# A change to a kernel

A Trainium2 kernel in Tile. Each change is traced through the code before it is run; then its result is given, and at the end why.

## The inputs

From the reference program:

~~~python
D_MODEL = 1024
BATCH = 1
SEQ = 512
DEPTH = 1
DEC_BATCH = 1
DEC_SEQ = 2048
PAST_LEN = 128
N_HEADS = 8
QK_NOPE = 64
QK_ROPE = 32
V_DIM = 64
Q_RANK = 256
KV_RANK = 128
ATTN_W = N_HEADS * V_DIM
Q_BLOCK = 128
ROPE_THETA = 10000.0
SSM_W = D_MODEL // 2
SSM_GROUP = 16
SSM_GROUPS = SSM_W // SSM_GROUP
SSM_STATE = 64
N_DIR = 2
DT_MIN = 1e-3
DT_MAX = 1e-1
IN_W = Q_RANK + KV_RANK + QK_ROPE + SSM_W
MIX_W = ATTN_W + SSM_W
D_FF = 4 * D_MODEL
EPS = 1e-6
kernel_name = "hymba_s5_mla_encoder"
_first_inputs = setup_inputs
_narrow_inputs = setup_inputs
~~~

The reference program's inputs, by name, type and shape:

~~~text
x_prompt: float32 [1, 512, 1024]
x_sample: float32 [1, 2048, 1024]
norm1_g: float32 [1, 1024]
w_in: float32 [1, 1024, 928]
q_norm_g: float32 [1, 256]
w_uq: float32 [1, 256, 768]
kv_norm_g: float32 [1, 128]
w_ukv: float32 [1, 128, 1024]
lam_re: float32 [1, 2, 32, 64]
lam_im: float32 [1, 2, 32, 64]
log_dt: float32 [1, 2, 32]
b_re: float32 [1, 2, 32, 64, 16]
b_im: float32 [1, 2, 32, 64, 16]
c_re: float32 [1, 2, 32, 16, 64]
c_im: float32 [1, 2, 32, 16, 64]
d_skip: float32 [1, 512]
w_glu: float32 [1, 512, 512]
b_glu: float32 [1, 512]
attn_out_g: float32 [1, 512]
ssm_out_g: float32 [1, 512]
w_out: float32 [1, 1024, 1024]
norm2_g: float32 [1, 1024]
w_mlp1: float32 [1, 1024, 4096]
w_mlp2: float32 [1, 4096, 1024]
final_g: float32 [1024]
~~~

## The kernel

This version passes the check below. Parts that the changes do not touch are left out, as marked.

~~~python
from contextlib import ExitStack
import numpy as np
import concourse.bass as bass
import concourse.tile as tile
from concourse import mybir
F32 = mybir.dt.float32
F32R = mybir.dt.float32r
AF = mybir.ActivationFunctionType
ALU = mybir.AluOpType
AX = mybir.AxisListType
PSUM = bass.MemoryType.PSUM
D = 1024
TP, TS = 512, 2048
T = TP + TS
NB = T // 512
H = 8
G = 32
EPS = 1e-6
SCALE = 1.0 / float(np.sqrt(96.0))
NJ = 322
FF = 4096
NG = 2
ENG = mybir.EngineType
ATT_COST = 1.2
PRE_COST = 1.28
WAIT = 3
DVE_SUM = (2, 4)
POOL_X = ()
GLU_AT = 20
MX = 3
HB = 10
SSM_COST = 8.5
R_COST = 5.2
Q_COST = 1.0
MANUAL = (ENG.PE, ENG.Activation, ENG.DVE, ENG.Pool, ENG.SP)
def order(n):
    return np.arange(n).reshape(n // 8, 8).T.reshape(-1)
def result(gen):
    while True:
        try:
            next(gen)
        except StopIteration as e:
            return e.value
class Weights:
    DMA, HI, LO = 6, 4, 3
    def __init__(self, build, pool, raw_pool, srcs):
        self.build, self.pool, self.raw_pool, self.srcs = build, pool, raw_pool, srcs
        self.raw, self.tiles = {}, {}
        self.n = [0, 0, 0]
        self.clock = self.used = 0
    def load(self, upto):
        while self.n[0] < min(upto, len(self.srcs)):
            raw = self.raw_pool.tile([128, 4, 128], F32, tag="wr", name="wr")
            self.build.dma(raw, self.srcs[self.n[0]][0])
            self.raw[self.n[0]] = raw
            self.n[0] += 1
    def cast(self, upto):
        while self.n[1] < min(upto, len(self.srcs)):
            i = self.n[1]
            self.load(i + 1)
            wh = self.pool.tile([128, 4, 128], F32R, tag="wh", name="wh")
            wl = self.pool.tile([128, 4, 128], F32R, tag="wl", name="wl")
            self.build.hi(wh, self.raw[i])
            self.tiles[i] = (wh, wl)
            self.n[1] += 1
    def rest(self, upto):
        while self.n[2] < min(upto, len(self.srcs)):
            i = self.n[2]
            self.cast(i + 1)
            wh, wl = self.tiles[i]
            self.build.lo(wl, self.raw.pop(i), wh, self.srcs[i][1])
            self.n[2] += 1
    def tick(self):
        c = self.clock
        if c % 1 == 0:
            self.rest(int(c) + self.LO)
        else:
            self.cast(int(c) + self.HI)
            self.load(int(c) + self.DMA)
        self.clock += 0.5
    def take(self):
        self.rest(self.used + 1)
        self.used += 1
        return self.tiles.pop(self.used - 1)
class Build:
    def __init__(self, tc, ins, outs):
        self.tc, self.nc, self.i, self.o = tc, tc.nc, ins, outs
    def dma(self, out, in_):
        self.nc.sync.dma_start(out=out, in_=in_)
    def hi(self, out, in_, **kw):
        self.nc.scalar.activation(out, in_, AF.Copy, **kw)
    def lo(self, out, in_, hi, eng=None):
        (eng or self.nc.vector).tensor_tensor(out, in_, hi.bitcast(F32), ALU.subtract)
    def mm3(self, ps, wh, wl, xh, xl, start=True, stop=True):
        mm = self.nc.tensor.matmul
        mm(ps, wh, xh, start=start, stop=False)
        mm(ps, wh, xl, start=False, stop=False)
        mm(ps, wl, xh, start=False, stop=stop)
    def pool(self, es, side, name, bufs, psum=False):
        kw = {"space": PSUM} if psum else {}
        return es.enter_context(self.tc.tile_pool(name=name, bufs=bufs, side=side, **kw))
    def constants(self, pool):
        nc = self.nc
        self.ones = pool.tile([128, 128], F32, name="ones")
        nc.vector.memset(self.ones, 1.0)
        self.ident = pool.tile([128, 128], F32, name="ident")
        self.dma(self.ident, self.i["ident"])
        self.mhalf = pool.tile([128, 1], F32, name="mhalf")
        nc.vector.memset(self.mhalf, -0.5)
        self.gains = pool.tile([128, 36], F32, name="gains")
# ... lines 111 to 114 left out
    def rstd(self, sq, dim, ps_pool, sp, ptag):
        nc = self.nc
        n = sq.shape[-1] // 128
        st = ps_pool.tile([128, n], F32, tag=ptag, name="stat")
        for j in range(n):
            nc.tensor.matmul(st[:, j:j + 1], sq[:, 128 * j:128 * j + 128], self.ones[:, 0:1], start=True, stop=True)
        c = sp.tile([128, n], F32, tag="stcol", name="stcol")
        nc.vector.tensor_scalar(c, st, 1.0 / dim, EPS, ALU.mult, ALU.add)
        yield
        nc.gpsimd.tensor_tensor(c, c, self.mhalf[:, 0:1].to_broadcast([128, n]), ALU.pow)
        yield
        yield
        r = ps_pool.tile([128, 128 * n], F32, tag=ptag, name="rstd")
        for j in range(n):
            nc.tensor.matmul(r[:, 128 * j:128 * j + 128], c[:, j:j + 1].to_broadcast([128, 128]), self.ident,
                             start=True, stop=True)
        return r
    def load_w(self, pool, raw_pool, name, nk, cols, step, gains=None):
        wh = pool.tile([128, nk, cols], F32R, name=name + "h")
        wl = pool.tile([128, nk, cols], F32R, name=name + "l")
        for k in range(0, nk, step):
            raw = raw_pool.tile([128, step, cols], F32, tag="wraw", name="wraw")
            self.dma(raw, self.i[name][:, k:k + step])
            if gains is None:
                self.hi(wh[:, k:k + step], raw)
                self.lo(wl[:, k:k + step], raw, wh[:, k:k + step])
                continue
            for j in range(step):
                g = gains[:, k + j:k + j + 1]
                self.hi(wh[:, k + j], raw[:, j], scale=g)
                self.nc.vector.scalar_tensor_tensor(wl[:, k + j], raw[:, j], g, wh[:, k + j].bitcast(F32),
                                                    ALU.mult, ALU.subtract)
        return wh, wl
    def ssum(self, x, n, sp, tag):
        nc = self.nc
        w = x.shape[-1]
        sq = sp.tile([128, n, w], F32, tag=tag, name=tag)
        for k in range(n):
            nc.scalar.activation(sq[:, k], x[:, k], AF.Square)
        m = n
        while m > 1:
            m //= 2
            nc.gpsimd.tensor_tensor(sq[:, 0:m], sq[:, 0:m], sq[:, m:2 * m], ALU.add)
        return sq[:, 0]
    def project_in(self, es, name, tiles, nt, xbufs, hbufs, stats, cost):
        nc = self.nc
        S = "right"
# ... lines 162 to 173 left out
        for t0 in range(0, T, nt):
# ... lines 175 to 177 left out
            if stats:
                x = xr.tile([128, 8, nt], F32, tag="x", name="x")
# ... lines 180 to 182 left out
            else:
                xs = []
                for k in range(0, 8, 2):
                    x = xr.tile([128, 2, nt], F32, tag="x", name="x")
                    self.dma(x, self.i["xT"][:, k:k + 2, t0:t0 + nt])
                    xs += [x[:, 0], x[:, 1]]
            for k in range(8):
                h_ = xp.tile([128, nt], F32R, tag="xh", name="xh")
                l_ = xp.tile([128, nt], F32R, tag="xl", name="xl")
# ... lines 192 to 195 left out
            if stats:
                acc = sp.tile([128, nt], F32, tag="acc", name="acc", bufs=2)
                add = nc.vector if b in DVE_SUM else nc.gpsimd
                for k in range(8):
                    sq = acc if k == 0 else sp.tile([128, nt], F32, tag="sq", name="sq", bufs=4)
# ... lines 201 to 205 left out
            todo = [(c0, mm, store, pm.tile([128, nt], F32, tag="mm", name="mm")) for c0, mm, store in tiles[:nps]]
# ... lines 207 to 210 left out
            for c0, mm, store in tiles[nps:]:
                ps = pm.tile([128, nt], F32, tag="mm", name="mm")
# ... lines 213 to 216 left out
            for c0, mm, store, ps in todo:
                o = op.tile([128, nt], F32, tag="o", name="o")
# ... lines 219 to 221 left out
    def store_u(self, m):
        def store(t0, o):
            if t0 < TP:
                d = self.uT[m][:, t0 // 64:(t0 + o.shape[1]) // 64, 0:64]
                j = 64
            else:
                d = self.uT[m][:, (t0 - TP) // 256:(t0 - TP + o.shape[1]) // 256, 64:320]
                j = 256
            self.dma(d, o.rearrange("p (t j) -> p t j", j=j))
        return store
    def store_c(self, m, mm):
        def store(t0, o):
            c = t0 % 512
            self.dma(self.cT[t0 // 512][m, 0:mm, c:c + o.shape[1]], o)
        return store
    def phase_qkv(self, es):
        tc, nc = self.tc, self.nc
        S = "right"
        wp = self.pool(es, S, "a3w", 1)
        rp = self.pool(es, S, "a3r", 1)
        sp = self.pool(es, S, "a3s", 1)
# ... lines 243 to 247 left out
        def norm_split(src, n, gains, dim, tag):
            c = sp.tile([128, n, 512], F32, tag="c" + tag, name="c" + tag)
            self.dma(c, src.rearrange("m p t -> p m t"))
            sq = self.ssum(c, n, sp, "sq")
            r = result(self.rstd(sq, dim, pm, sp, "mm"))
            ch = sp.tile([128, n, 512], F32R, tag="ch" + tag, name="ch" + tag)
            cl = sp.tile([128, n, 512], F32R, tag="cl" + tag, name="cl" + tag)
            for k in range(n):
                nc.vector.scalar_tensor_tensor(c[:, k], c[:, k], gains[:, k:k + 1], r, ALU.mult, ALU.mult)
                self.hi(ch[:, k], c[:, k])
                self.lo(cl[:, k], c[:, k], ch[:, k])
            return ch, cl
        def put(ps, store):
            o = op.tile([128, 2, 512], F32R, tag="qk", name="qk")
            self.hi(o[:, 0], ps)
            self.lo(o[:, 1], ps, o[:, 0])
            store(o.bitcast(F32))
        for b in range(NB):
            tok = slice(b * 512, (b + 1) * 512)
            cq_t = sp.tile([128, 512], F32, tag="cos", name="cos")
            sn_t = sp.tile([128, 512], F32, tag="sin", name="sin")
            sk_t = sp.tile([64, 512], F32, tag="sik", name="sik")
# ... lines 270 to 274 left out
            kr = sp.tile([64, 512], F32, tag="kr", name="kr")
            self.dma(kr, self.cT[b][3, 0:64])
            t1 = sp.tile([32, 512], F32, tag="t1", name="t1")
            t2 = sp.tile([32, 512], F32, tag="t2", name="t2")
            nc.vector.tensor_tensor(t1, kr[0:32], cq_t[0:32], ALU.mult)
            nc.vector.tensor_tensor(t2, kr[32:64], sk_t[32:64], ALU.mult)
            nc.vector.tensor_tensor(t1, t1, t2, ALU.add)
            ko = op.tile([32, 2, 512], F32R, tag="qk", name="kro")
            self.hi(ko[:, 0], t1)
# ... lines 284 to 286 left out
            for m in range(4):
                ps = pm.tile([128, 512], F32, tag="mm", name="mm")
                self.mm3(ps, kvh[:, 0, cols(m)], kvl[:, 0, cols(m)], ckh[:, 0], ckl[:, 0])
                def store(o, m=m):
                    self.dma(self.Ks[b][2 * m:2 * m + 2], o)
                put(ps, store)
                yield 1.2 * Q_COST
            for t in range(4):
                ps = pm.tile([128, 512], F32, tag="mm", name="mm")
                tt = slice(t * 128, (t + 1) * 128)
                self.mm3(ps, ckh[:, 0, tt], ckl[:, 0, tt], kvh[:, 0, 512:], kvl[:, 0, 512:])
                vo = op.tile([128, 4, 4, 64], F32R, tag="qk", name="vo")
                pv = ps.rearrange("p (a e d) -> p a e d", a=4, e=2)
                self.hi(vo[:, :, 1:3], pv)
                self.lo(vo[:, :, 0:4:3], pv, vo[:, :, 1:3])
                self.dma(self.Vs[b][t], vo.rearrange("p a (e s) d -> p (a e) (s d)", e=2).bitcast(F32))
                yield 1.2 * Q_COST
            rp_ = []
            for m in (4, 5, 0, 1, 2, 3):
                ps = pm.tile([128, 512], F32, tag="mm", name="mm")
                for k in range(2):
                    self.mm3(ps, uqh[:, k, cols(m)], uql[:, k, cols(m)], cqh[:, k], cql[:, k], k == 0, k == 1)
                if m < 4:
                    def store(o, m=m):
                        self.dma(self.Qs[b][2 * m:2 * m + 2, 0:64], o)
                    put(ps, store)
                else:
                    c_ = sp.tile([128, 512], F32, tag=f"rc{m}", name=f"rc{m}")
                    s_ = sp.tile([128, 512], F32, tag=f"rs{m}", name=f"rs{m}")
                    nc.vector.tensor_tensor(c_, ps, cq_t, ALU.mult)
                    nc.vector.tensor_tensor(s_, ps, sn_t, ALU.mult)
                    rp_.append((c_, s_))
                    if m == 5:
# ... lines 320 to 322 left out
                        for r_, c_ in ((0, c1), (1, c2)):
                            def store(o, r_=r_):
                                self.dma(self.Qs[b][:, 64 + 16 * r_:80 + 16 * r_], o)
                            put(c_, store)
                yield 2.0 * Q_COST
    def cmul(self, outr, outi, ar, ai, br, bi, t, engs, conj=False):
        e1, e2 = engs
        t1, t2 = t
        e1.tensor_tensor(t1, ar, br, ALU.mult)
        e2.tensor_tensor(t2, ai, bi, ALU.mult)
        e1.tensor_tensor(outr, t1, t2, ALU.add if conj else ALU.subtract)
        e2.tensor_tensor(t1, ai, br, ALU.mult)
        e1.tensor_tensor(t2, ar, bi, ALU.mult)
        e2.tensor_tensor(outi, t1, t2, ALU.subtract if conj else ALU.add)
    def ssm_prep(self, kp, tp):
        nc = self.nc
        V, S = nc.vector, nc.scalar
        def t32(name, pool=tp, n=32):
            return pool.tile([128, n], F32, name=name)
        par = tp.tile([128, 3, 32], F32, name="par")
# ... lines 343 to 366 left out
        P = tp.tile([128, 2, 32, 9], F32, name="P")
        tm = tp.tile([128, 2, 32, 16], F32, name="tm")
# ... lines 369 to 380 left out
        e8 = tp.tile([128, 2, 32], F32, name="e8")
# ... lines 382 to 390 left out
        self.r8 = kp.tile([128, 32], F32, name="r8")
# ... lines 392 to 394 left out
        self.pin = kp.tile([128, 2, 32, 8], F32, name="pin")
        pw = tp.tile([128, 2, 32, 8], F32, name="pw")
# ... lines 397 to 400 left out
        self.pout = kp.tile([128, 2, 32, 8], F32, name="pout")
# ... lines 402 to 411 left out
        bf = tp.tile([128, 2, 32], F32, name="bf")
# ... lines 413 to 415 left out
        B = tp.tile([128, 2, 32, 16], F32, name="B")
        self.dma(B, self.i["Bm"])
        self.bb = kp.tile([128, 2, 32, 16], F32, name="bb")
# ... lines 419 to 421 left out
        self.C = kp.tile([128, 2, 32, 16], F32, name="C")
        self.dma(self.C, self.i["Cm"])
        self.nCi = kp.tile([128, 32, 16], F32, name="nCi")
        V.tensor_scalar(self.nCi, self.C[:, 1], -1.0, None, ALU.mult)
        self.Cz = kp.tile([128, 2, 32, 2, 16], F32, name="Cz")
# ... lines 427 to 431 left out
        self.Dc = kp.tile([128, 32], F32, name="Dc")
        self.dma(self.Dc, self.i["Dm"])
        self.mask = kp.tile([128, NJ], F32, name="mask")
        self.dma(self.mask, self.i["mask"])
        self.Es = kp.tile([128, 2, 32, 32], F32, name="Es")
        self.Ek = kp.tile([128, 4, 3, 32], F32, name="Ek")
        E, te = self.Es, tp.tile([128, 2, 32, 16], F32, name="te")
        st_ = tp.tile([128, 2, 32], F32, name="step")
# ... lines 440 to 444 left out
        while w < 512:
# ... lines 446 to 453 left out
            t1, nx = t32("sqe"), tp.tile([128, 2, 32], F32, tag="nx", name="nx")
# ... lines 455 to 461 left out
    def ssm(self, es):
        tc, nc = self.tc, self.nc
        V, S, GP = nc.vector, nc.scalar, nc.gpsimd
        L = "left"
# ... lines 466 to 471 left out
        NU = 2
        Ub = [bp.tile([128, NJ], F32, name=f"U{n}") for n in range(NU)]
# ... lines 474 to 476 left out
        def prep(gb):
            gs = slice(NG * gb, NG * gb + NG)
            shp = [128, NG, 8, 16]
            tm = bp.tile([128, 2, NG, 8, 16], F32, tag="tm", name="tm")
            bh = lambda x: x.unsqueeze(3).to_broadcast(shp)
            bt = lambda x: x.unsqueeze(2).to_broadcast(shp)
            M = bp.tile([128, 2, NG, 8, 16], F32, tag="M", name="M")
            self.cmul(M[:, 0], M[:, 1], bh(self.pin[:, 0, gs]), bh(self.pin[:, 1, gs]),
                      bt(self.bb[:, 0, gs]), bt(self.bb[:, 1, gs]), (tm[:, 0], tm[:, 1]), (GP, GP))
            O = bp.tile([128, 2, NG, 8, 16], F32, tag="O", name="O")
# ... lines 487 to 495 left out
            Oh = wp.tile([128, 2, NG, 128], F32R, tag="Oh", name="Oh")
            Ol = wp.tile([128, 2, NG, 128], F32R, tag="Ol", name="Ol")
# ... lines 498 to 500 left out
            dd = bp.tile([128, NG, 16], F32, tag="dd", name="dd")
            V.tensor_tensor(dd, self.ident[:, 0:16].unsqueeze(1).to_broadcast([128, NG, 16]),
                            self.Dc[:, gs].unsqueeze(2).to_broadcast([128, NG, 16]), ALU.mult)
            ws = bp.tile([128, NG, 2, 16], F32, tag="ws", name="ws")
            kw = ps_y.tile([128, NG, 2, 16], F32, tag="y", name="kw")
# ... lines 506 to 514 left out
            W = self.Wd[gb]
# ... lines 516 to 519 left out
            Tr = bp.tile([128, NG, 128], F32, tag="Tr", name="Tr")
# ... lines 521 to 524 left out
            Th = wp.tile([128, NG, 128], F32R, tag="Th", name="Th")
            Tl = wp.tile([128, NG, 128], F32R, tag="Tl", name="Tl")
            self.hi(Th, Tr)
            self.lo(Tl, Tr, Th, GP)
            Mh = wp.tile([128, 2, NG, 128], F32R, tag="Mh", name="Mh")
            Ml = wp.tile([128, 2, NG, 128], F32R, tag="Ml", name="Ml")
            tr = ps_y.tile([128, 2, NG, 128], F32, tag="y", name="tr")
# ... lines 532 to 537 left out
        def front(gg):
            U = Ub[gg % NU]
# ... lines 540 to 543 left out
            Uh = gp.tile([128, NJ], F32R, tag="Uh", name="Uh")
            Ul = gp.tile([128, NJ], F32R, tag="Ul", name="Ul")
            self.hi(Uh, U)
            self.lo(Ul, U, Uh, GP)
            E = gp.tile([128, 3, NJ], F32, tag="E", name="E")
            GP.tensor_copy(E[:, 0:2, 0:32], self.Es[:, :, gg])
            te = bp.tile([128, 2, 2, 128], F32, tag="te", name="te")
# ... lines 551 to 558 left out
            dec = ps_d.tile([128, NJ], F32, tag="dec", name="dec")
            S.activation(dec, self.mask, AF.Copy, scale=self.r8[:, gg:gg + 1])
            return Uh, Ul, E, dec
        def core(gg, ws, fr):
# ... lines 563 to 567 left out
            St = ps_s.tile([128, 2, 512], F32, tag="S", name="S")
# ... lines 569 to 571 left out
            r1 = gp.tile([128, 2, NJ], F32, tag="r1", name="r1")
# ... lines 573 to 587 left out
            x1 = gp.tile([128, 2, NJ], F32, tag="x1", name="x1", bufs=1)
# ... lines 589 to 591 left out
            Xh = gp.tile([128, 2, NJ], F32R, tag="Xh", name="Xh")
            Xl = gp.tile([128, 2, NJ], F32R, tag="Xl", name="Xl")
            self.hi(Xh, Yv)
            self.lo(Xl, Yv, Xh)
            yp = ps_y.tile([128, NJ], F32, tag="y", name="yp")
# ... lines 597 to 599 left out
            ge = gp.tile([128, NJ], F32, tag="ge", name="ge")
# ... lines 601 to 616 left out
    def load_glu(self, k):
        self.dma(self.w_raw, self.i["w_glu"][:, k])
        self.hi(self.w_glu[0][:, k], self.w_raw)
        self.lo(self.w_glu[1][:, k], self.w_raw, self.w_glu[0][:, k])
    def glu(self, es, wp):
        tc, nc = self.tc, self.nc
        L = "left"
        gp = self.pool(es, L, "gg", 2)
        op = self.pool(es, L, "go", 2)
        pm = self.pool(es, L, "gps", 2, True)
        wh, wl = self.w_glu
        bg = wp.tile([128, 2, 4], F32, name="bg")
        self.dma(bg[:, 0], self.i["b_glu"])
        nc.vector.tensor_scalar(bg[:, 1], bg[:, 0], 0.5, None, ALU.mult)
        for b in range(NB):
            g = gp.tile([128, 4, 512], F32, tag="g", name="g")
            gv = g.rearrange("p m (t j) -> p m t j", j=(64 if b == 0 else 256))
            for m in range(4):
                if b == 0:
                    self.dma(gv[:, m], self.gT[m, :, ::-1, 0:64])
                else:
                    self.dma(gv[:, m], self.gT[m, :, 9 - 2 * b:7 - 2 * b if b < 4 else None:-1, 65:321])
            gh = gp.tile([128, 4, 512], F32R, tag="gh", name="gh")
            gl = gp.tile([128, 4, 512], F32R, tag="gl", name="gl")
            self.hi(gh, g)
            self.lo(gl, g, gh)
            for m in range(4):
                c = slice(128 * m, 128 * m + 128)
                ps = pm.tile([128, 512], F32, tag="mm", name="mm")
                for k in range(4):
                    self.mm3(ps, wh[:, k, c], wl[:, k, c], gh[:, k], gl[:, k], k == 0, k == 3)
                th = op.tile([128, 512], F32, tag="th", name="th")
                nc.scalar.activation(th, ps, AF.Tanh, scale=0.5, bias=bg[:, 1, m:m + 1])
                nc.vector.tensor_scalar(th, th, 0.5, 0.5, ALU.mult, ALU.add)
                so = op.tile([128, 512], F32, tag="so", name="so")
                nc.vector.tensor_tensor(so, th, g[:, m], ALU.mult)
                self.dma(self.sT[b][:, m], so)
                yield 2.6
    def attention(self, es):
        tc, nc = self.tc, self.nc
        V, S, GP, PE = nc.vector, nc.scalar, nc.gpsimd, nc.tensor
        R = "right"
        cp = self.pool(es, R, "tc", 1)
        qp = self.pool(es, R, "tq", 2)
        pp = self.pool(es, R, "tp", 4)
        ep = self.pool(es, R, "te", 1)
# ... lines 663 to 665 left out
        Vt = [cp.tile([128, 16, 3, 64], F32R, name=f"V{n}") for n in range(2)]
        Kt = [cp.tile([97, 4, 2, 512], F32R, name=f"K{n}") for n in range(2)]
        onesel = cp.tile([128, 2, 128], F32, name="onesel")
        for e in range(2):
# ... lines 670 to 672 left out
            V.tensor_copy(Kt[e][96:97, :, 0], self.ones[96:97, 0:1].unsqueeze(2).to_broadcast([1, 4, 512]))
        prompt = [[(h, 0, h // 2, 1) for h in hs] for hs in ((0, 2), (4, 6), (1, 3), (5, 7))]
        sample = [[(h, b, 0, 4) for b in qb] for qb in ((1, 2), (3, 4)) for h in range(H)]
        def load_q(job):
            q = qp.tile([97, 2, 2, 512], F32R, tag="q", name="q")
            (h, b, _, n), (h2, b2, _, _) = job
            src = self.Qs[b:b2 + 1, h] if n > 1 else self.Qs[b, h:h2 + 1:2]
            self.dma(q[0:96].bitcast(F32), src.rearrange("b p c j -> p b c j"))
            return q
        def load_k(e, k, r):
            self.dma(Kt[e][0:64].bitcast(F32), k.rearrange("b p c j -> p b c j"))
            self.dma(Kt[e][64:96].bitcast(F32), r.rearrange("b p c j -> p b c j"))
        def load_v(e, v):
            self.dma(Vt[e][:, :, e:e + 2].bitcast(F32), v.rearrange("b t p d -> p (b t) d"))
        def load(job):
            h = job[0][0]
            load_k(h % 2, self.Ks[1:5, h], self.Kr[1:5])
            return load_q(job)
        def load_vs(job):
            h = job[0][0]
            load_v(h % 2, self.Vs[1:5, :, :, h])
        def maxpass(job, q):
            mx = ep.tile([128, 8, 4], F32, tag="mx", name="mx")
            nc_ = job[0][3]
            for i in range(8):
                h, _, c0, _ = job[i // 4]
                for c in range(nc_):
                    if st["alone"] and (i + c) % MX:
                        ps = ps_s.tile([128, 512], F32, tag="s", name="m")
                    else:
                        ps = ps_m.tile([128, 512], F32, tag="m", name="m")
                    PE.matmul(ps, q[0:96, i // 4, 0, i % 4 * 128:i % 4 * 128 + 128],
                              Kt[h % 2][0:96, c0 + c, 0], start=True, stop=True)
                    V.tensor_reduce(mx[:, i, c:c + 1], ps, AX.X, ALU.max)
                    yield
            if nc_ > 1:
                m1 = ep.tile([128, 8], F32, tag="m1", name="m1")
                V.tensor_reduce(m1, mx, AX.X, ALU.max)
            else:
                m1 = mx[:, :, 0]
            yield
            ps = ps_m.tile([128, 512], F32, tag="m", name="mt")
            PE.transpose(ps[0:8, 0:128], m1, self.ident)
            nm = ep.tile([8, 128], F32R, tag="nm", name="nm")
            S.activation(nm, ps[0:8, 0:128], AF.Copy, scale=-1.0)
            for i in range(2):
                self.dma(q[96:97, i, 0].bitcast(F32), nm[4 * i:4 * i + 4].bitcast(F32))
            yield
        class Half:
            def __init__(self, key, q, i):
                self.h, self.b, self.c0, slots = key
                self.e, self.q, self.n = self.h % 2, q[:, i], 4 * slots
                self.prev = self.acc = self.A = None
        late, ready = [], []
        st = {"n": 0, "open": None, "fin": None, "free": -1, "done": 0, "alone": False}
        def tick(a=None, i=0):
            st["n"] += 1
            n = st["n"]
            if a is not None:
                k, q = Kt[a.e], a.q
                b, ks = a.c0 + i // 4, slice(i % 4 * 128, i % 4 * 128 + 128)
                ps = ps_s.tile([128, 512], F32, tag="s", name="s")
                PE.matmul(ps, k[0:96, b, 1, ks], q[0:96, 0], start=True, stop=False)
                PE.matmul(ps, k[0:96, b, 0, ks], q[0:96, 1], start=False, stop=False)
                PE.matmul(ps, k[0:97, b, 0, ks], q[0:97, 0], start=False, stop=True)
                ph = pp.tile([128, 512], F32R, tag="ph", name="ph")
                pl = pp.tile([128, 512], F32R, tag="pl", name="pl")
                S.activation(ps, ps, AF.Exp, scale=SCALE)
                self.hi(ph, ps)
            yield
            if st["fin"] is not None:
                finish(st["fin"])
                st["fin"], st["open"], st["free"] = None, None, n
            for _ in range(2):
                if not ready or ready[0][0] >= n:
                    break
                _, o, j, h_, l_ = ready[0]
                if st["open"] is not o:
                    if st["open"] is not None or st["free"] >= n:
                        break
                    st["open"] = o
                    o.A = ps_a.tile([128, 512], F32, tag="A", name="A")
                    o.B = ps_a.tile([128, 512], F32, tag="B", name="B")
                ready.pop(0)
                v, t = Vt[o.e], 4 * o.c0 + j
                vb = v[:, t, 0:2] if o.e else v[:, t, 1:3]
                PE.matmul(o.A, v[:, t, o.e:o.e + 2].rearrange("p a d -> p (a d)"), h_,
                          start=(j == 0), stop=(j == o.n - 1))
                PE.matmul(o.B, vb.rearrange("p a d -> p (a d)"), l_, start=(j == 0), stop=False)
                if j == o.n - 1:
                    st["fin"] = o
                    break
            while late:
                o, j, ps_, h_, l_ = late.pop(0)
                self.lo(l_, ps_, h_)
                if j == 0:
                    o.prev = h_
                elif j == 1:
                    o.acc = ep.tile([128, 512], F32, tag="acc", name="acc", bufs=2)
                    GP.tensor_tensor(o.acc, o.prev.bitcast(F32), h_.bitcast(F32), ALU.add)
                else:
                    GP.tensor_tensor(o.acc, o.acc, h_.bitcast(F32), ALU.add)
                ready.append((n, o, j, h_, l_))
            if a is not None:
                late.append((a, i, ps, ph, pl))
        def finish(a):
# ... lines 779 to 782 left out
            al = ep.tile([128, 512], F32, tag="al", name="al")
            bt = ep.tile([128, 512], F32, tag="bt", name="bt")
# ... lines 785 to 793 left out
        def flush():
            while late or ready or st["fin"] is not None:
                result(tick())
                yield 0.6
        def run(job, q, nx, nq, late_v, begin):
            n, done = 8 * job[0][3], 0
            mp = maxpass(nx, nq) if nx else None
            n_max = 2 + 8 * nx[0][3] if nx else 0
            halves = [Half(key, q, i) for i, key in enumerate(job)]
            st["alone"] = not begin
            for s in range(n):
                if s == 6 and late_v:
                    load_vs(nx)
                t = tick(halves[s * 2 // n], s % (n // 2))
                for x in (0.5, 1):
                    next(t, None)
                    while mp and done * (n - 2 - begin) < n_max * (s + x - begin):
                        next(mp, None)
                        done += 1
                    yield ATT_COST / 2
            st["alone"] = True
            for _ in mp or ():
                pass
            st["alone"] = False
        for e in range(2):
            load_k(e, self.Ks[0, e::2], self.Kr[0:1].to_broadcast([4, 32, 2, 512]))
            if e == 0:
                qs = {0: load_q(prompt[0])}
            self.dma(Vt[e].rearrange("p (h t) s d -> p h t s d", h=4)[:, :, :, e:e + 2].bitcast(F32),
                     self.Vs[0, :, :, e::2].rearrange("t p h d -> p h t d"))
        jobs = prompt + sample
        np_ = len(prompt)
        result(maxpass(jobs[0], qs[0]))
        for j, job in enumerate(jobs):
            if j == np_:
                yield "manual"
            nx = jobs[j + 1] if j + 1 < len(jobs) else None
            big = nx and j + 1 >= np_
            if nx:
                qs[j + 1] = load(nx) if big else load_q(nx)
            yield from run(job, qs.pop(j), nx, qs.get(j + 1), big, 5 if j >= np_ else 0)
        yield from flush()
    def split(self, dst_h, dst_l, src, eng=None):
        self.hi(dst_h, src)
        self.lo(dst_l, src, dst_h, eng)
    def norm(self, xs, dim, pp):
        acc = self.mt.tile([128, 512], F32, tag="acc", name="acc", bufs=1)
        for k, x in enumerate(xs):
            self.add_square(acc, x, k)
            yield
        yield
        return (yield from self.rstd(acc, dim, pp, self.mt, "p"))
    def add_square(self, acc, x, k):
        if k == 0:
            self.nc.scalar.activation(acc, x, AF.Square)
            return
        t = self.mt.tile([128, 512], F32, tag="sq", name="sq", bufs=2)
        self.nc.scalar.activation(t, x, AF.Square)
        self.nc.gpsimd.tensor_tensor(acc, acc, t, ALU.add)
    def mlp_pre(self, b, hx, pp, wo):
        nc = self.nc
        V, S, GP = nc.vector, nc.scalar, nc.gpsimd
        tok = slice(b * 512, (b + 1) * 512)
        x = hx.tile([128, 8, 512], F32, tag="xa", name="xa")
        h = hx.tile([128, 8, 512], F32R, tag="h", name="h")
        l = hx.tile([128, 8, 512], F32R, tag="l", name="l")
        cs = self.mt.tile([128, 8, 4], F32, tag="cs", name="cs", bufs=1)
# ... lines 861 to 864 left out
        for _ in range(WAIT if b < 2 else 10):
# ... lines 866 to 870 left out
        def scale(ks, r):
            prev = None
            for k in ks:
                V.scalar_tensor_tensor(x[:, k], x[:, k], self.gm[:, k:k + 1], r, ALU.mult, ALU.mult)
                self.hi(h[:, k], x[:, k])
                if prev is not None:
                    self.lo(l[:, prev], x[:, prev], h[:, prev])
                prev = k
                yield
            self.lo(l[:, prev], x[:, prev], h[:, prev])
        def rows():
            for k in range(4):
                rr = self.mt.tile([128, 512], F32, tag="rr", name="rr", bufs=2)
                for e in range(2):
                    self.dma(rr[64 * e:64 * e + 64], dr[2 * k + e:2 * k + e + 1].to_broadcast([64, 512]))
                yield rr
        rs = rows()
# ... lines 888 to 900 left out
        acc = self.mt.tile([128, 512], F32, tag="acc", name="acc", bufs=1)
        for m in range(8):
            ps = pp.tile([128, 512], F32, tag="p", name="ps")
# ... lines 904 to 917 left out
        h = hx.tile([128, 8, 512], F32R, tag="h", name="h")
        l = hx.tile([128, 8, 512], F32R, tag="l", name="l")
        prev = None
        for k in range(8):
            t = self.mt.tile([128, 512], F32, tag="sq", name="t", bufs=2)
# ... lines 923 to 927 left out
    def mlp(self, b, side):
        nc = self.nc
        V, S, GP = nc.vector, nc.scalar, nc.gpsimd
# ... lines 931 to 933 left out
        def step():
            nonlocal todo
            for f in later.pop(0) if later else ():
                f()
            self.ws.tick()
            if todo is None:
                todo = side()
            if todo is not None:
                next(todo, None)
        def hidden():
            ps = self.mp.tile([128, 512], F32, tag="p", name="ps")
# ... lines 945 to 952 left out
            t = self.mt.tile([128, 512], F32, tag="t", name="t", bufs=2)
            zh = self.mz.tile([128, 512], F32R, tag="zh", name="zh")
            zl = self.mz.tile([128, 512], F32R, tag="zl", name="zl")
# ... lines 956 to 959 left out
        def project(zs, final):
            for m0 in (0, 4):
                ws = [self.ws.take() for _ in range(2)]
                for m in range(4):
                    step()
                    ps = self.mp.tile([128, 512], F32, tag="p", name="ps")
                    for j, ((wh, wl), (zh, zl)) in enumerate(zip(ws, zs)):
                        self.mm3(ps, wh[:, m], wl[:, m], zh, zl, j == 0, j == 1)
                        yield 0.64
                    V.tensor_tensor(xa[:, m0 + m], ps, xa[:, m0 + m], ALU.add)
                    if final is not None:
                        self.add_square(final, xa[:, m0 + m], m0 + m)
# ... lines 972 to 980 left out
        acc = self.mt.tile([128, 512], F32, tag="acc", name="acc", bufs=1)
# ... lines 982 to 986 left out
    def mlp_tail(self, b, pp):
        xa = self.streams[b][2]
        yield
        r = yield from self.rstd(self.sq, D, pp, self.mt, "p")
        yield
        for k in range(8):
            self.nc.vector.scalar_tensor_tensor(xa[:, k], xa[:, k], self.gf[:, k:k + 1], r, ALU.mult, ALU.mult)
            if k % 2:
                self.dma(self.o["yT"][:, k - 1:k + 1, b * 512:(b + 1) * 512], xa[:, k - 1:k + 1])
            yield
    def w_list(self, kind):
        P, V = self.nc.gpsimd, self.nc.vector
        if kind == "out":
            return [(self.i["w_out"][m][:, k:k + 4], V) for m in range(8) for k in (4, 0)]
        out = []
        nf = FF // 128
        for f in range(nf):
            out += [(self.i["w1"][f][:, k:k + 4], V if f == 0 else P) for k in (0, 4)]
            if f % 2 == 0 and f or f == nf - 1:
                f0 = f - 1 if f == nf - 1 else f - 2
                out += [(self.i["w2"][f0 + j][:, k:k + 4], V) for k in (0, 4) for j in range(2)]
        return out
    def mlps(self):
        yield "manual"
        self.streams = {}
        with ExitStack() as es, ExitStack() as es_r:
            L = "left"
# ... lines 1014 to 1022 left out
            def costed(gen):
                for c in gen:
                    yield c or PRE_COST
# ... lines 1026 to 1035 left out
                def gen():
                    if b > 1:
                        yield from self.mlp_tail(b - 1, mp)
                        yield from (None for _ in range(40))
                    if b + 1 < NB:
                        yield from self.mlp_pre(b + 1, hr if b % 2 else hl, mp, wo)
# ... lines 1042 to 1066 left out
    def left(self, upto):
        with ExitStack() as gl:
            wp = self.pool(gl, "left", "gw", 1)
            self.w_glu = [wp.tile([128, 4, 512], F32R, name="w_glu" + c) for c in "hl"]
            self.w_raw = wp.tile([128, 512], F32, name="w_raw")
            with ExitStack() as keep:
                kp = self.pool(keep, "left", "sk", 1)
                self.rs1 = kp.tile([128, NB, 512], F32, name="rs1")
                with ExitStack() as es:
                    yield from self.ssm_prep(kp, self.pool(es, "left", "st", 1))
                yield "u01"
                with ExitStack() as es:
                    yield from self.ssm(es)
                yield "proj"
            self.flags.add("ssm")
            yield from self.glu(gl, wp)
        if upto < 4:
            return
        yield from self.mlps()
    def right(self, upto):
        u = [self.store_u(m) for m in range(4)]
        c = [self.store_c(m, mm) for m, mm in enumerate((128, 128, 128, 64))]
        with ExitStack() as es:
            yield from self.project_in(es, "w_u", [(0, 128, u[0]), (128, 128, u[1])], 512, 2, 10, True, 5.2)
        self.flags.add("u01")
        with ExitStack() as es:
            tiles = [(0, 128, u[2]), (128, 128, u[3]), (256, 128, c[0]), (384, 128, c[1]),
                     (512, 128, c[2]), (640, 64, c[3])]
            yield from self.project_in(es, "w_r", tiles, 256, 3, HB, False, R_COST)
        self.flags |= {"u23", "proj"}
        with ExitStack() as es:
            yield from self.phase_qkv(es)
        if upto < 3:
            return
        yield "ssm"
        with ExitStack() as es:
            yield from self.attention(es)
        self.flags.add("attend")
    def run(self, upto=99):
        self.scratch()
        self.flags = set()
        with ExitStack() as root:
            self.constants(self.pool(root, "left", "const", 1))
            threads = [self.left(upto), self.right(upto)]
            state = drive([[0.0, i, g, None] for i, g in enumerate(threads)], self.flags)
            if state:
                self.flags.add("manual")
                with self.tc.manual_schedule(engines=set(MANUAL)):
                    drive(state, self.flags)
def drive(state, flags):
    while state:
        ready = [s for s in state if s[3] is None or s[3] in flags]
# ... lines 1119 to 1135 left out
def layouts(inputs):
    f = {k: np.asarray(v) for k, v in inputs.items()}
    A = np.ascontiguousarray
# ... lines 1139 to 1144 left out
    kr = w[:, :, 384:416]
# ... lines 1146 to 1159 left out
    d["cosT"] = A(np.tile(cos, (8, 1)))
    d["sinT"] = A(np.tile(sin, (8, 1)))
# ... lines 1162 to 1182 left out
def finish(yT):
    y = np.asarray(yT).transpose(1, 0, 2).reshape(D, T).T
    outs = []
    for y_, n in ((y[:TP], TP), (y[TP:], TS)):
        o = np.empty((1, n, D), np.float32)
        o[0, order(n)] = y_
        outs.append(o)
    return tuple(outs)
def kernel(**inputs):
    import concourse.bacc as bacc
    from concourse.bass_utils import run_bass_kernel_spmd
    nc = bacc.Bacc("TRN2", target_bir_lowering=False, num_devices=1)
    arrays = layouts(inputs)
    ins = {k: nc.dram_tensor(k, v.shape, mybir.dt.from_np(v.dtype), kind="ExternalInput").ap()
           for k, v in arrays.items()}
    outs = {"yT": nc.dram_tensor("yT", (128, 8, T), F32, kind="ExternalOutput").ap()}
    with tile.TileContext(nc, schedule_with_timeline_sim=True) as tc:
        Build(tc, ins, outs).run()
    r = run_bass_kernel_spmd(nc, [arrays], core_ids=[0])
    return finish(r.results[0]["yT"])
~~~

## The check

Each version is built for the chip and then run in the instruction-level simulator with its race detector on. The run must end, and the outputs must be finite and agree with the reference within bounds. A version can fail by a data race, a semaphore race, a deadlock, NaN or inf, wrong values, a read of memory that it has not written, or a refusal by the build. The simulator fills memory that was never written with NaN and refuses most reads of bytes that still belong to an earlier tile. Tile gives a tile its slot at its first write; tiles of one tag take their slots in the order in which the code first writes them, while other ready work may be reordered; a deadlock over slots is found when the kernel is built.

## Change 1, to the kernel above

~~~diff
--- before.py
+++ after.py
@@ -27,6 +27,9 @@
 DVE_SUM = (2, 4)
 POOL_X = ()
 GLU_AT = 20
+GLU_LAG = 0.0
+QB = 1
+PT = 2
 MX = 3
 HB = 10
 SSM_COST = 8.5
@@ -246,21 +249,29 @@
         uqh, uql = self.load_w(wp, rp, "w_uq", 2, 768, 1)
         cols = lambda m: slice(m * 128, (m + 1) * 128)
         def norm_split(src, n, gains, dim, tag):
-            c = sp.tile([128, n, 512], F32, tag="c" + tag, name="c" + tag)
+            c = sp.tile([128, n, 512], F32, tag="c" + tag, name="c" + tag, bufs=QB)
             self.dma(c, src.rearrange("m p t -> p m t"))
             sq = self.ssum(c, n, sp, "sq")
             r = result(self.rstd(sq, dim, pm, sp, "mm"))
-            ch = sp.tile([128, n, 512], F32R, tag="ch" + tag, name="ch" + tag)
-            cl = sp.tile([128, n, 512], F32R, tag="cl" + tag, name="cl" + tag)
+            ch = sp.tile([128, n, 512], F32R, tag="ch" + tag, name="ch" + tag, bufs=QB)
+            cl = sp.tile([128, n, 512], F32R, tag="cl" + tag, name="cl" + tag, bufs=QB)
             for k in range(n):
                 nc.vector.scalar_tensor_tensor(c[:, k], c[:, k], gains[:, k:k + 1], r, ALU.mult, ALU.mult)
                 self.hi(ch[:, k], c[:, k])
                 self.lo(cl[:, k], c[:, k], ch[:, k])
             return ch, cl
-        def put(ps, store):
+        turn = [0]
+        def evac(ps):
+            turn[0] += 1
+            if turn[0] % PT:
+                return ps, nc.vector
+            o = op.tile([128, 512], F32, tag="ev", name="ev")
+            nc.scalar.activation(o, ps, AF.Copy)
+            return o, nc.gpsimd
+        def put(src, store):
             o = op.tile([128, 2, 512], F32R, tag="qk", name="qk")
-            self.hi(o[:, 0], ps)
-            self.lo(o[:, 1], ps, o[:, 0])
+            self.hi(o[:, 0], src[0])
+            self.lo(o[:, 1], src[0], o[:, 0], src[1])
             store(o.bitcast(F32))
         for b in range(NB):
             tok = slice(b * 512, (b + 1) * 512)
@@ -272,10 +283,10 @@
             self.dma(sk_t[32:64], self.i["sinK"][:, tok])
             ckh, ckl = norm_split(self.cT[b][2:3], 1, self.gkv, 128, "k")
             cqh, cql = norm_split(self.cT[b][0:2], 2, self.gq, 256, "q")
-            kr = sp.tile([64, 512], F32, tag="kr", name="kr")
+            kr = sp.tile([128, 512], F32, tag="rc5", name="kr")[0:64]
             self.dma(kr, self.cT[b][3, 0:64])
-            t1 = sp.tile([32, 512], F32, tag="t1", name="t1")
-            t2 = sp.tile([32, 512], F32, tag="t2", name="t2")
+            t1 = sp.tile([128, 512], F32, tag="rc4", name="t1")[0:32]
+            t2 = sp.tile([128, 512], F32, tag="rs4", name="t2")[0:32]
             nc.vector.tensor_tensor(t1, kr[0:32], cq_t[0:32], ALU.mult)
             nc.vector.tensor_tensor(t2, kr[32:64], sk_t[32:64], ALU.mult)
             nc.vector.tensor_tensor(t1, t1, t2, ALU.add)
@@ -289,16 +300,17 @@
                 self.mm3(ps, kvh[:, 0, cols(m)], kvl[:, 0, cols(m)], ckh[:, 0], ckl[:, 0])
                 def store(o, m=m):
                     self.dma(self.Ks[b][2 * m:2 * m + 2], o)
-                put(ps, store)
+                put(evac(ps), store)
                 yield 1.2 * Q_COST
             for t in range(4):
                 ps = pm.tile([128, 512], F32, tag="mm", name="mm")
                 tt = slice(t * 128, (t + 1) * 128)
                 self.mm3(ps, ckh[:, 0, tt], ckl[:, 0, tt], kvh[:, 0, 512:], kvl[:, 0, 512:])
                 vo = op.tile([128, 4, 4, 64], F32R, tag="qk", name="vo")
-                pv = ps.rearrange("p (a e d) -> p a e d", a=4, e=2)
+                pv, eng = evac(ps)
+                pv = pv.rearrange("p (a e d) -> p a e d", a=4, e=2)
                 self.hi(vo[:, :, 1:3], pv)
-                self.lo(vo[:, :, 0:4:3], pv, vo[:, :, 1:3])
+                self.lo(vo[:, :, 0:4:3], pv, vo[:, :, 1:3], eng)
                 self.dma(self.Vs[b][t], vo.rearrange("p a (e s) d -> p (a e) (s d)", e=2).bitcast(F32))
                 yield 1.2 * Q_COST
             rp_ = []
@@ -309,7 +321,7 @@
                 if m < 4:
                     def store(o, m=m):
                         self.dma(self.Qs[b][2 * m:2 * m + 2, 0:64], o)
-                    put(ps, store)
+                    put(evac(ps), store)
                 else:
                     c_ = sp.tile([128, 512], F32, tag=f"rc{m}", name=f"rc{m}")
                     s_ = sp.tile([128, 512], F32, tag=f"rs{m}", name=f"rs{m}")
@@ -323,7 +335,7 @@
                         for r_, c_ in ((0, c1), (1, c2)):
                             def store(o, r_=r_):
                                 self.dma(self.Qs[b][:, 64 + 16 * r_:80 + 16 * r_], o)
-                            put(c_, store)
+                            put((c_, nc.gpsimd), store)
                 yield 2.0 * Q_COST
     def cmul(self, outr, outi, ar, ai, br, bi, t, engs, conj=False):
         e1, e2 = engs
@@ -673,8 +685,8 @@
             V.tensor_copy(Kt[e][96:97, :, 0], self.ones[96:97, 0:1].unsqueeze(2).to_broadcast([1, 4, 512]))
         prompt = [[(h, 0, h // 2, 1) for h in hs] for hs in ((0, 2), (4, 6), (1, 3), (5, 7))]
         sample = [[(h, b, 0, 4) for b in qb] for qb in ((1, 2), (3, 4)) for h in range(H)]
-        def load_q(job):
-            q = qp.tile([97, 2, 2, 512], F32R, tag="q", name="q")
+        def load_q(job, pool=qp):
+            q = pool.tile([97, 2, 2, 512], F32R, tag="q", name="q")
             (h, b, _, n), (h2, b2, _, _) = job
             src = self.Qs[b:b2 + 1, h] if n > 1 else self.Qs[b, h:h2 + 1:2]
             self.dma(q[0:96].bitcast(F32), src.rearrange("b p c j -> p b c j"))
@@ -724,7 +736,7 @@
                 self.e, self.q, self.n = self.h % 2, q[:, i], 4 * slots
                 self.prev = self.acc = self.A = None
         late, ready = [], []
-        st = {"n": 0, "open": None, "fin": None, "free": -1, "done": 0, "alone": False}
+        st = {"n": 0, "open": None, "fin": None, "free": -1, "done": 0, "alone": False, "v": None}
         def tick(a=None, i=0):
             st["n"] += 1
             n = st["n"]
@@ -795,43 +807,58 @@
             while late or ready or st["fin"] is not None:
                 result(tick())
                 yield 0.6
-        def run(job, q, nx, nq, late_v, begin):
-            n, done = 8 * job[0][3], 0
-            mp = maxpass(nx, nq) if nx else None
-            n_max = 2 + 8 * nx[0][3] if nx else 0
+        def run(job, q, plan):
+            n = 8 * job[0][3]
+            done = [0] * len(plan)
             halves = [Half(key, q, i) for i, key in enumerate(job)]
-            st["alone"] = not begin
             for s in range(n):
-                if s == 6 and late_v:
-                    load_vs(nx)
+                if s == 6 and st["v"] is not None:
+                    load_vs(st["v"])
+                    st["v"] = None
                 t = tick(halves[s * 2 // n], s % (n // 2))
                 for x in (0.5, 1):
                     next(t, None)
-                    while mp and done * (n - 2 - begin) < n_max * (s + x - begin):
-                        next(mp, None)
-                        done += 1
+                    for i, (mp, total, s0, s1) in enumerate(plan):
+                        while done[i] < total and done[i] * (s1 - s0) < total * (s + x - s0):
+                            next(mp, None)
+                            done[i] += 1
                     yield ATT_COST / 2
-            st["alone"] = True
-            for _ in mp or ():
-                pass
-            st["alone"] = False
+        own = ExitStack()
+        pq = self.pool(own, R, "tpq", 2)
         for e in range(2):
             load_k(e, self.Ks[0, e::2], self.Kr[0:1].to_broadcast([4, 32, 2, 512]))
             if e == 0:
-                qs = {0: load_q(prompt[0])}
+                qs = {0: load_q(prompt[0], pq)}
             self.dma(Vt[e].rearrange("p (h t) s d -> p h t s d", h=4)[:, :, :, e:e + 2].bitcast(F32),
                      self.Vs[0, :, :, e::2].rearrange("t p h d -> p h t d"))
         jobs = prompt + sample
         np_ = len(prompt)
+        first = None
+        st["alone"] = True
         result(maxpass(jobs[0], qs[0]))
         for j, job in enumerate(jobs):
-            if j == np_:
-                yield "manual"
-            nx = jobs[j + 1] if j + 1 < len(jobs) else None
-            big = nx and j + 1 >= np_
-            if nx:
-                qs[j + 1] = load(nx) if big else load_q(nx)
-            yield from run(job, qs.pop(j), nx, qs.get(j + 1), big, 5 if j >= np_ else 0)
+            plan = []
+            if j < np_:
+                if j + 1 < np_:
+                    qs[j + 1] = load_q(jobs[j + 1], pq)
+                    plan.append((maxpass(jobs[j + 1], qs[j + 1]), 10, 0, 6))
+                if j == np_ - 2:
+                    qs[np_] = load(jobs[np_])
+                    first = maxpass(jobs[np_], qs[np_])
+                    st["v"] = jobs[np_]
+                    plan.append((first, 10, 2, 8))
+                elif j == np_ - 1:
+                    plan.append((first, 24, 0, 6))
+            else:
+                if j == np_:
+                    own.close()
+                    st["alone"] = False
+                    yield "manual"
+                if j + 1 < len(jobs):
+                    qs[j + 1] = load(jobs[j + 1])
+                    st["v"] = jobs[j + 1]
+                    plan.append((maxpass(jobs[j + 1], qs[j + 1]), 34, 5, 30))
+            yield from run(job, qs.pop(j), plan)
         yield from flush()
     def split(self, dst_h, dst_l, src, eng=None):
         self.hi(dst_h, src)
@@ -1071,7 +1098,6 @@
             self.w_raw = wp.tile([128, 512], F32, name="w_raw")
             with ExitStack() as keep:
                 kp = self.pool(keep, "left", "sk", 1)
-                self.rs1 = kp.tile([128, NB, 512], F32, name="rs1")
                 with ExitStack() as es:
                     yield from self.ssm_prep(kp, self.pool(es, "left", "st", 1))
                 yield "u01"
@@ -1079,6 +1105,7 @@
                     yield from self.ssm(es)
                 yield "proj"
             self.flags.add("ssm")
+            yield GLU_LAG
             yield from self.glu(gl, wp)
         if upto < 4:
             return
@@ -1086,14 +1113,16 @@
     def right(self, upto):
         u = [self.store_u(m) for m in range(4)]
         c = [self.store_c(m, mm) for m, mm in enumerate((128, 128, 128, 64))]
-        with ExitStack() as es:
-            yield from self.project_in(es, "w_u", [(0, 128, u[0]), (128, 128, u[1])], 512, 2, 10, True, 5.2)
-        self.flags.add("u01")
-        with ExitStack() as es:
-            tiles = [(0, 128, u[2]), (128, 128, u[3]), (256, 128, c[0]), (384, 128, c[1]),
-                     (512, 128, c[2]), (640, 64, c[3])]
-            yield from self.project_in(es, "w_r", tiles, 256, 3, HB, False, R_COST)
-        self.flags |= {"u23", "proj"}
+        with ExitStack() as keep:
+            self.rs1 = self.pool(keep, "right", "rs", 1).tile([128, NB, 512], F32, name="rs1")
+            with ExitStack() as es:
+                yield from self.project_in(es, "w_u", [(0, 128, u[0]), (128, 128, u[1])], 512, 2, 10, True, 5.2)
+            self.flags.add("u01")
+            with ExitStack() as es:
+                tiles = [(0, 128, u[2]), (128, 128, u[3]), (256, 128, c[0]), (384, 128, c[1]),
+                         (512, 128, c[2]), (640, 64, c[3])]
+                yield from self.project_in(es, "w_r", tiles, 256, 3, HB, False, R_COST)
+            self.flags |= {"u23", "proj"}
         with ExitStack() as es:
             yield from self.phase_qkv(es)
         if upto < 3:
~~~

### Trace

1. Hunks in order.
- Constants `GLU_LAG = 0.0`, `QB = 1`, `PT = 2`.
- `norm_split`: `bufs=QB` on tags `c*`, `ch*`, `cl*` in `sp`.
- New `evac`: every second call copies PSUM to SBUF tag `ev` in `op` and picks GpSimd; `put` takes (source, engine).
- `kr`, `t1`, `t2` move to tags `rc5`, `rc4`, `rs4`.
- K, V and Q stores go through `evac`; the rope `put` uses GpSimd.
- `load_q` takes a pool; `st["v"]` added.
- `run` follows a `plan`; the final drain loop goes.
- New pool `tpq` (2 bufs); the first sample job's K, Q and maxpass start in prompt job 2.
- `rs1` moves to pool `rs` on the right; `yield GLU_LAG` added.

2. `bufs=QB`: `sp` is `self.pool(es, S, "a3s", 1)`, so 1 equals the old count.

3. Does GpSimd reach PSUM? The Trainium skill, "PSUM — Partial Sum Buffer", states that GpSimd cannot touch it. Odd `turn` returns `ps, nc.vector`; even `turn` returns SBUF `o, nc.gpsimd`. The `lo` operands `o[:, 0]`, `o[:, 1]` and `vo` are SBUF, as are `c_` from `sp`. An F32R output from GpSimd is accepted by the builder in `self.lo(Tl, Tr, Th, GP)`. On ScalarE the copy to `ev` precedes `hi`, which reads it under a tracked dependency. In the V loop `vo` is declared before `ev`, under another tag; `ev` needs only the previous `lo` to finish, so no slot cycle forms. The `op` buffer count is left out.

4. Shared tags, one slot each. Per block: `rc5` holds `kr`, then `c_` at m=5; `rc4` holds `t1`, then `c_` at m=4; `rs4` holds `t2`, then `s_`. `kr` is last read by the `t2` multiply, `t2` by the add, `t1` by the `ko` split, all before the m loop. The next block's `kr` waits for the rope `put`, which depends on nothing later. Partitions stay `[0:64]` and `[0:32]`.

5. `rs1` is now released when `keep` closes after both `project_in` calls. No printed line reads it; lines of `project_in` and `ssm` that might are left out.

6. Plan counts. Prompt maxpass yields 8 + 1 + 1 = 10; sample 32 + 2 = 34. The last yield follows the `q[96:97, i, 0]` DMAs. For (10, 0, 6), n=8: `done*6 < 10*(s+x)` gives done 10 at s+x=5.5 (54 < 55). For (first, 10, 2, 8): at s+x=7.5, 54 < 55, done 10. For (first, 24, 0, 6): 23·6=138 < 144 at s+x=6; 10+24=34. For (34, 5, 30), n=32: 33·25=825 < 34·24.5=833 at s+x=29.5. Every maxpass finishes without the drain.

7. K overwrite. At j=2 `load(jobs[4])` has h=0 and writes `Kt[0]`. Prompt jobs 0 and 1 (heads 0,2,4,6) traced all their `Kt[0]` score matmuls already; jobs 2 and 3 use `Kt[1]`. At j=4, `load(jobs[5])` writes `Kt[1]` after job 3. Both orders hold.

8. V overwrite. `st["v"] = jobs[4]` at j=2 fires `load_vs` at s=6 of job 2, into `Vt[0]`. Job 1 (heads 4, 6) ends at tick 16; its last PV matmuls must be traced before tick 23 (s=6 loads before that tick). An item issued at tick n leaves `late` at n+1, stamped n+1, and is poppable at n+2. Halves: A (ticks 1–4), B (5–8), and so on. A pops at 3,4,5,6; finish at 7 sets `free`=7, blocking. B pops two at 8, one at 9, one at 10; finish 11. Job 1: first half pops 12,12,13,14; finish 15; second half (ticks 13–16) pops 16,16,17,18; finish 19. Job 2's s=6 is after tick 22, so `Vt[0]` is free. For j=4 the load of `Vt[1]` follows job 3's last pops two ticks into job 4, likewise before s=6.

9. Q slots. `tpq`: q0, q1, q2, q3 over 2 slots; q2 is loaded at j=1 after job 0's score matmuls, its last readers. `tq` holds qs[4], qs[5] and rotates as before. `own.close()` at j=4 comes after job 3; `tpq` is the last pool opened on the right, so it closes first.

10. Two maxpasses now overlap in job 2: MP3 (for job 3) and `first`. Tags `mx`, `m1`, `nm` live in `ep = self.pool(es, R, "te", 1)`, and `mx = ep.tile([128, 8, 4], F32, tag="mx", name="mx")` has no `bufs`, so one slot. MP3 progress by s+x: 0.5→1, 1→2, 1.5→3, 2→4, 2.5→5, 3→5, 3.5→6, 4→7, 4.5→8, 5→9, 5.5→10. `first` takes its first step when 0 < 10·(s+x−2), at 2.5. It then writes its own `mx[:, 0, 0:1]` on VectorE. MP3's `mx` is released only after `PE.transpose(ps[0:8, 0:128], m1, ...)`, where `m1 = mx[:, :, 0]`, traced at 5.5. So the second `mx` cannot get its slot until MP3 ends.

11. Can the scheduler defer `first`? This part precedes `yield "manual"`, so other ready work may move, but tiles of one tag are first written in code order. With `alone` true, `(i + c) % 3 == 0` takes tag `m`, the rest tag `s`. `first` steps: 2.5→(0,0) `m`; 3→(0,1) `s`; 3.5→(0,2) `s`; 4→(0,3) `m`; 4.5→(1,0),(1,1) `s`; 5→none; 5.5→(1,2) `m`. Each of these PSUM tiles is read only by a `tensor_reduce` into the blocked `mx`, so none is released. MP3 afterwards needs i=5 (`s`, at 3.5), i=6 (`m`, at 4), i=7 (`s`, at 4.5) and `mt` (`m`, at 5.5, planned before `first`'s step).

12. Count the held slots. At MP3's i=6, `first` holds one `m` tile; at `mt` it holds two, (0,0) and (0,3). `mt` therefore needs a third `m` slot. At i=7, `first` holds two `s` tiles, so a third `s` slot is needed too. The `ps_s`, `ps_m`, `ps_a` sizes are in lines 663–665, left out. PSUM has 8 banks; each of these tiles fills one. `ps_a` takes at least 2 (`A`, `B`), and `gps` takes 2 while `glu` runs beside attention after flag `ssm`. That leaves at most 4 for `s` and `m` together, against the 3 + 3 required. Even with `gps` closed, only an exact 3/3/2 split would fit, and tick tiles in `s` queue behind `first`'s held tiles.

13. The cycle: the second `mx` waits on MP3's transpose (or its i=6 reduce with one `m` slot); that needs a PSUM slot held by `first`; `first`'s tile waits on its reduce, which waits for the second `mx`. No reordering breaks it, since tag order is fixed by the code.

14. Remaining: `tpq` adds 2 × 8 KiB per partition; the SBUF total cannot be formed. `yield GLU_LAG` passes a cost to `drive`, partly left out.

15. Weighing. Steps 2–9 close. The slot cycle of steps 10–13 holds on every schedule given the bank budget and would be found at build. A space refusal from `tpq` or a late reader of `rs1` is only possible. The expected result is a deadlock over `mx` and the PSUM `m`/`s` slots.

Verdict before the run: it deadlocks (chance of passing: 10 in 100).

### Result

The version deadlocked.

~~~text
DeadlockException: Deadlock detected!
Tile mx_7949 (needed by I-7952, InstTensorReduce from kernel.py::718) is waiting for a slot of tag 'mx' (without tag= or offset=, a tile's tag is its name) of pool 'te' (bufs=1); all of that tag's slots are held by mx_7882.
Tile m_8009 (needed by I-8010, InstMatmult from kernel.py::716) is waiting for a slot of tag 'm' (without tag= or offset=, a tile's tag is its name) of pool 'tpm' (bufs=1); all of that tag's slots are held by m_7950.
Tile s_8033 (needed by I-8034, InstMatmult from kernel.py::747) is waiting for a slot of tag 's' (without tag= or offset=, a tile's tag is its name) of pool 'tps' (bufs=3); all of that tag's slots are held by m_7965, m_7979, m_8026.
If the tiles on a line above must be live at the same time, raise bufs= for their tag or give some of them another tag.
  line 1228, in kernel: with tile.TileContext(nc, schedule_with_timeline_sim=True) as tc:
~~~

## Trying a fix

Step 10 found it: `mx_7949` waits in `te` (bufs=1) for `mx_7882`. Steps 11–13 cover `m_8009` behind `m_7950` and `s_8033` behind `m_7965`, `m_7979`, `m_8026`. Two maxpasses overlap by design, so `mx` needs two slots; delaying `first` would lose that overlap.

~~~diff
--- before.py
+++ after.py
@@ -705,5 +705,5 @@
             load_v(h % 2, self.Vs[1:5, :, :, h])
         def maxpass(job, q):
-            mx = ep.tile([128, 8, 4], F32, tag="mx", name="mx")
+            mx = ep.tile([128, 8, 4], F32, tag="mx", name="mx", bufs=2)
             nc_ = job[0][3]
             for i in range(8):
~~~

With a slot for each `mx`, every reduction can run and release its PSUM tile, so the single `m` slot and three `s` slots keep turning. `m1`, `nm` and `mt` are used by one maxpass at a time. The cost is 128 bytes per partition of data. The remaining risk is a hidden fault after the build, in the manual part or in left-out readers of `rs1`; it weighs less than the closed cycle. Chance of passing: 77 in 100.

The patched version passed the check.

The pass confirms that a second `mx` slot breaks the cycle and that no other fault of the change fails this check; the patched version was not run on a chip. The patch cures the fault for the check and keeps the overlap, for one more small SBUF slot. Starting `first` at 6, with `(first, 10, 6, 8)`, is another place to mend, untested, but would give up that overlap.

## Why change 1 failed

The rule comes from the message: tiles that must be live at the same time need enough `bufs` for their tag, or different tags. `mx` is live from a pass's first reduce to its transpose, or to the `m1` reduce. Before the change `run` drove one `mp` and drained it with `for _ in mp or ():` before the next began, so one slot was enough.

On a chip. The build stops while the instructions are being ordered, so no program exists and nothing reaches a chip.

The trace in hindsight. Steps 10–13 decided it. Step 13's branch "its i=6 reduce with one `m` slot" matches the message.

Step 11 miscounts the later steps of `first`. At s+x=4.5 only (1,0) runs, since 24 < 25 but 30 is not below 25. (1,1), tag `s`, falls at 5.5 (30 < 35), and (1,2), tag `m`, falls at 6 (36 < 40). The error does not touch step 12, whose counts use only (0,0) to (0,3).

Step 12 rested on left-out pool sizes; the message gives `tpm` 1 and `tps` 3, a total of 4, which equals its bound. Steps 3, 5 and 14 also rested on left-out lines. The patched version keeps `ev`, `rs1` and `tpq` unchanged, which settles those doubts for the check.

To carry over. When a change interleaves two instances of one generator, list every tag each instance allocates. Check that the second instance does not wait for a tag whose slots the first holds while it holds slots of another tag that the first still needs.
